# A change to a kernel

A Trainium2 kernel in raw Bass. Each change is traced through the code before it is run; then its result is given, and at the end why.

## The inputs

From the reference program:

~~~python
D_MODEL = 1024
BATCH = 1
SEQ = 512
DEPTH = 2
N_MIXERS = 2
N_HGRN_LAYERS = (DEPTH + 1) // 2
N_DSA_LAYERS = DEPTH // 2
HGRN_EXPAND = 128
HGRN_HEADS = D_MODEL // HGRN_EXPAND
HGRN_DK = HGRN_EXPAND
HGRN_DV = D_MODEL // HGRN_HEADS
HGRN_CHUNK = 32
ATT_HEADS = 16
ATT_HEAD_DIM = D_MODEL // ATT_HEADS
ATT_KV_HEADS = 2
ATT_GROUP = ATT_HEADS // ATT_KV_HEADS
IDX_HEADS = 8
IDX_HEAD_DIM = 64
TOPK_MAX = 256
Q_BLOCK = 128
DSA_SPLITS = (ATT_HEADS * ATT_HEAD_DIM, ATT_KV_HEADS * ATT_HEAD_DIM, ATT_KV_HEADS * ATT_HEAD_DIM,
              IDX_HEADS * IDX_HEAD_DIM, IDX_HEAD_DIM, IDX_HEADS)
DSA_IN_WIDTH = sum(DSA_SPLITS)
REL_BUCKETS = 32
REL_MAX_DIST = 128
D_FF = 2816
CONV_WIDTH = 3
EPS = 1e-6
NEG_BIG = -1e30
TINY = 1e-30
N_MIXERS_2 = 3
GRID_W = 64
N_HEADS = 16
HEAD_DIM = D_MODEL // N_HEADS
N_KV_HEADS = 4
ROPE_THETA = 10000.0
HY_ORDER = 2
HY_EMB_DIM = 33
HY_FILTER_WIDTH = 64
HY_FAST_DECAY = 0.3
HY_SLOW_DECAY = 1.5
HY_TARGET = 1e-2
S5_GROUP = 16
def setup_inputs(seed=0):
    out = dict(first_inputs(seed))
    for name, value in second_inputs(seed + 1).items():
        if name != "x":
            out[name + "_2"] = value
    return out
def setup_inputs(seed=0):
    import zlib
    import numpy as np
    out = dict(_drawn_inputs(seed))
    spreads = {}
    factors = {'rel_bias': 4.501,
     'ffn_conv_b': 3.834,
     'norm1_g_2': 4.652,
     'norm2_g_2': 6.547,
     'final_g_2': 2.957,
     'attn_q_gain_2': 8.0,
     'attn_k_gain_2': 8.0,
     'hy_conv_b_2': 4.749,
     'hy_f_b1_2': 4.105,
     'hy_f_b2_2': 3.017,
     'hy_f_freq_2': 8.0,
     'ffn_conv_b_2': 8.0}
    for name, (base, spread) in spreads.items():
        noise = np.random.default_rng([zlib.crc32(name.encode()), seed]).standard_normal(out[name].shape)
        drawn = base * np.exp(spread * noise) if base else spread * noise
        out[name] = __import__('jax').numpy.asarray(drawn.astype(out[name].dtype))
    for name, factor in factors.items():
        out[name] = (out[name] * factor).astype(out[name].dtype)
    return out
~~~

## The kernel

This version passes the check below. Parts that the changes do not touch are left out, as marked.

~~~python
import math
from contextlib import ExitStack
import numpy as np
import concourse.bass as bass
from concourse import mybir
F = mybir.dt.float32
R = mybir.dt.float32r
ALU = mybir.AluOpType
ACTF = mybir.ActivationFunctionType
AX_X = mybir.AxisListType.X
MUL, ADD, SUB = ALU.mult, ALU.add, ALU.subtract
L = 512
D = 1024
NT = D // 128
# ... lines 15 to 27 left out
STAT, OTHER, OB, HB = 7, 3, 3, 7
# ... lines 29 to 33 left out
UNITS = {"dsa": [(j, tt, 128 * (tt + 1)) for j in range(8) for tt in range(4)],
         "attn": [(j, tt, L) for j in range(8) for tt in range(4)]}
ALAG = 3
TBANK = (4, 7)
def logit_bank(u, e):
    return 2 * (u % 2) + e
# ... lines 40 to 46 left out
ADA = {0: (0, 0, 6), 1: (0, 6, 6), 2: (1, 0, 12)}
# ... lines 48 to 55 left out
    at = 0
# ... lines 57 to 66 left out
def shape_constants():
# ... lines 68 to 84 left out
    inv = (f32(1.0) / (f32(10000.0) ** (np.arange(n_freq, dtype=f32) / f32(n_freq)))).astype(f32)
    pos = np.arange(L)
    ang = np.concatenate([(pos // 64).astype(f32)[:, None] * inv, (pos % 64).astype(f32)[:, None] * inv], axis=1)
# ... lines 88 to 93 stand in the diff
    perm[i, i + 1] = 1.0
    c["perm"] = perm
    order = np.concatenate([np.arange(0, L, 2), np.arange(1, L, 2)])
# ... lines 97 to 115 left out
    def then_inc(self, sem, by):
        return self
# ... lines 118 to 122 left out
    def wait_ge(self, sem, value):
        if self.e is not None and self.seen.get(sem, 0) < value:
            self.seen[sem] = value
            self.e.wait_ge(sem, value)
    @property
    def matmul(self):
        return self.e.matmul if self.e else nothing
# ... lines 130 to 133 left out
    def activation(self):
        return self.e.activation if self.e else nothing
# ... lines 136 to 142 left out
    def tensor_tensor(self):
        return self.e.tensor_tensor if self.e else nothing
    @property
    def tensor_scalar(self):
        return self.e.tensor_scalar if self.e else nothing
    @property
    def scalar_tensor_tensor(self):
        return self.e.scalar_tensor_tensor if self.e else nothing
# ... lines 151 to 157 left out
    def reciprocal(self):
        return self.e.reciprocal if self.e else nothing
# ... lines 160 to 169 left out
    def memset(self):
        return self.e.memset if self.e else nothing
# ... lines 172 to 178 left out
    def mark(self, name, *events, by=1):
        self.total[name] = self.total.get(name, 0) + by
        for event in events:
            self.value[event] = (name, self.total[name])
        self.newest[name.split("_")[0]] = (name, self.total[name])
        return (self.handles[name] if self.handles else None), by
    def end(self, engine, stage):
        self.value["end", stage, engine] = self.newest[engine]
    def at(self, *event):
        if self.counted is None:
            return None, 0
        name, value = self.counted[event]
        return self.handles[name], value
# ... lines 192 to 197 left out
        placed, at = [], 0
# ... lines 199 to 262 left out
def build(nc, A, out):
    ctx = ExitStack()
    with ctx:
        names = [0]
# ... lines 267 to 273 stand in the diff
        wh = [sb([128, CW], R) for _ in range(NW)]
        wl = [sb([128, CW], R) for _ in range(NW)]
        vec = sb([128, NVEC])
        ident, ones = sb([128, 128]), sb([128, 128])
        quad = sb([128, 4, L])
# ... lines 279 to 284 stand in the diff
        cact = sb([128, 8])
# ... lines 286 to 291 left out
        with ExitStack() as st:
            H = Memory()
# ... lines 294 to 305 left out
        with ExitStack() as st:
            S = Memory()
# ... lines 308 to 324 left out
        with ExitStack() as st:
            T = Memory()
            T.q = sb([128, 8, L], stack=st)
# ... lines 328 to 334 stand in the diff
            T.PT = [sb([128, 4, L], stack=st), quad]
            T.mx, T.nm, T.sm, T.rs = (sb([128, 8], stack=st) for _ in range(4))
# ... lines 337 to 348 left out
        def v(name, i=0, n=1):
            a, m = VEC[name]
            assert i + n <= m
            return vec[:, a + i:a + i + n]
# ... lines 353 to 392 left out
        mark, at = signals.mark, signals.at
        def pe_program(pe):
            mark, at, end = signals.mark, signals.at, signals.end
            freed = [None] * 8
            def wait_bank(b):
                for event in freed[b] or ():
                    pe.wait_ge(*at(*event))
# ... lines 400 to 412 left out
            def project(sem, key, banks, done, then, tile=None, ready=None, rows=None, cols=(0, 1)):
                it = items[key]
                a, b = w_views(it)
                tile = tile or (lambda k: (hh[:, k, :], hl[:, k, :]))
                rows = rows or range(it["kt"])
                wait_weights(key)
                if rows[0] == 0:
                    for j in cols:
                        wait_bank(banks[j])
                for k in rows:
                    for event in ready(k):
                        pe.wait_ge(*at(*event))
                    for j in cols:
                        bk = banks[j]
                        c = slice(128 * j, 128 * j + 128)
                        last = k == it["kt"] - 1
                        m = product(ps[bk][:, :], [((a[:, k, c], b[:, k, c]), tile(k))], k == 0, last)
                        if last:
                            m.then_inc(*mark(sem, done[j], *([("used", key)] if j == 1 else [])))
                            freed[bk] = then[j]
# ... lines 433 to 441 left out
            def sums(bank, squares, first, last):
                for tt in range(4):
# ... lines 444 to 461 stand in the diff
                            wait_bank((STAT, OTHER)[i])
                        pe.wait_ge(*at("sq", r, i, j))
                        sums((STAT, OTHER)[i], (ht if i else sq)[j % 2], j == 0, j == NT - 1).then_inc(
                            *mark("pe_stat", ("sq_used", r, i, j), *([("stat", r, i)] if j == NT - 1 else [])))
# ... lines 466 to 472 stand in the diff
                        project(sem, keys[n], banks[n % 2], names, then, tile=tile, ready=ready, cols=(1,))
                    else:
                        project(sem, keys[n], banks[n % 2], names, then, tile=tile, ready=ready)
# ... lines 476 to 504 left out
            def hgrn():
# ... lines 506 to 550 left out
                def values(h):
                    i, hc = h % 2, slice(128 * h, 128 * h + 128)
                    wait_bank(OB)
                    for c in range(4):
                        for tt in range(4):
                            pe.wait_ge(*at("i", c, tt))
                    pe.wait_ge(*at("collect", h, 7))
                    pe.wait_ge(*at("collect", h, 8))
                    for s in range(2):
                        pe.matmul(ps[OB][:, 256:512], H.I[:, s, hc], H.SO[:, 256 * s:256 * s + 256], start=s == 0, stop=False, **kw)
                    pe.matmul(ps[OB][:, 128:256], H.I[:, 0, hc], H.SO[:, 512:640], start=False, stop=False, **kw)
                    pe.matmul(ps[OB][:, 384:512], H.I[:, 2, hc], H.SO[:, 640:768], start=False, stop=False, **kw).then_inc(
                        *mark("pe_hgrn", ("far_used", h)))
                    pe.wait_ge(*at("collect", h, 6))
                    pe.wait_ge(*at("collect", h, None))
                    for tt in range(4):
                        c = slice(128 * tt, 128 * tt + 128)
                        m = pe.matmul(ps[OB][:, c], H.I[:, tt, hc], H.S[i][:, c], start=False, stop=tt == 3, **kw)
                    m.then_inc(*mark("pe_hgrn", ("o_mm", h)))
                    freed[OB] = [("o", h)]
                def head_sums(h):
# ... lines 572 to 579 stand in the diff
                for h in range(8):
                    for i, n in enumerate(ORDER):
                        if h < 7 and i < NT:
# ... lines 583 to 587 left out
                        if i == 6 and h:
# ... lines 589 to 597 stand in the diff
                ready = lambda k: [("h", stage, k, "hi"), ("h", stage, k, "lo")]
                done, turns = [0], [0]
# ... lines 600 to 639 left out
            def attend(stage, logits, value, M):
# ... lines 641 to 653 left out
                def values(j):
                    b = OBANK[j % 2]
                    if j >= 2:
                        for part in ("hi", "lo"):
                            pe.wait_ge(*at("h", f"{stage}_o", j - 2, part))
                    else:
                        wait_bank(b)
                    for tt in range(4):
                        for e in range(2):
                            pe.wait_ge(*at("pt", stage, 4 * j + tt, e))
                    for s in range(4):
                        q0 = 128 * s if stage == "dsa" else 0
                        for e in range(2):
                            m = pe.matmul(ps[b][64 * e:64 * e + 64, q0:L], value(j, s), M.PT[e][:, s, q0:L], start=s == 0, stop=s == 3,
# ... lines 668 to 680 stand in the diff
                ready = lambda k: [("h", "dsa", k, "hi"), ("h", "dsa", k, "lo")]
                for c in range(2):
                    project("pe_dsa", ("dsa", "ix", c), (0, 1) if c else (2, 3), [("qi_mm", 2 * c + i) for i in range(2)],
# ... lines 684 to 740 left out
                residual("pe_dsa", 5, [("dsa", "out", j) for j in range(4)], ((2, 3), (4, 5)),
# ... lines 742 to 751 stand in the diff
                def rotate_middle(n):
                    b1, b2 = ((4, 5), (6, 7))[n % 2]
                    wait_bank(b1)
# ... lines 755 to 785 stand in the diff
                for g in range(2):
                    project("pe_attn", ("attn", "kk", g), (0, 1) if g else (2, 3), [("rot_mm", 2 * g + i) for i in range(2)],
                            [[("rot_sq", 2 * g + i)] for i in range(2)], ready=ready)
# ... lines 789 to 817 left out
            def hyena():
# ... lines 819 to 928 left out
                residual("pe_hy", 14, [("hy", "out", j) for j in range(4)], ((2, 3), (4, 5)),
# ... lines 930 to 936 stand in the diff
# ... lines 937 to 962 left out
        def act_program(act):
# ... lines 964 to 967 left out
            def split(number):
# ... lines 969 to 975 left out
                elif it["before"] is not None:
                    act.wait_ge(*at("used", by_number[it["before"]]["key"]))
# ... lines 978 to 986 stand in the diff
                    t = ht[j % 2]
# ... lines 988 to 990 left out
                    else:
                        act.wait_ge(*at("t", stage, j))
                        m = act.activation(hh[:, j, :], t[:, :], ACTF.Identity, bias=mod[:, shift + j:shift + j + 1])
                    m.then_inc(*mark("act_h", ("h", stage, j, "hi")))
# ... lines 995 to 1001 stand in the diff
                    act.activation(warm[:, :], eps[:, :], ACTF.Sqrt).then_inc(*mark("act_stat"))
                for i in ((0, 1) if gain else (0,)):
                    g = v("final_norm", j) if i else 1.0
                    act.wait_ge(*at("x", r, j))
                    dst = (ht if i else sq)[j % 2]
# ... lines 1007 to 1009 left out
            def residual(r, keys, stats=True, gain=False):
                for n in range(4):
                    if stats:
                        squares(r, 2 * n, gain)
                        squares(r, 2 * n + 1, gain)
                    if n < 3 or not stats:
                        ahead(keys[n])
# ... lines 1017 to 1031 left out
            def hgrn():
# ... lines 1033 to 1047 left out
                def head_inputs(h):
# ... lines 1049 to 1057 left out
                    act.copy(H.Q[i][:, :], ps[1][:, :]).then_inc(*mark("act_hgrn", ("q", h)))
                    act.wait_ge(*at("lb", 5))
# ... lines 1060 to 1066 stand in the diff
                        act.wait_ge(*at("far_used", h - 1))
                    dst, src = (H.SO[:, 0:512], slice(0, 512)) if n == 8 else (H.SO[:, 512:768], slice(0, 256))
                    act.copy(dst, ps[level_bank(h, n)][:, src]).then_inc(*mark("act_hgrn", ("collect", h, n)))
                head_inputs(0)
                ahead(("hgrn", "fq", 0))
                for h in range(8):
                    for i in range(len(ORDER)):
                        if h < 7 and i == 7:
# ... lines 1075 to 1080 stand in the diff
                    act.wait_ge(*at("o_mm", h))
                    if h >= 2:
                        act.wait_ge(*at("o2_sum", h - 2))
# ... lines 1084 to 1086 left out
                    else:
                        act.wait_ge(*at("h", "hgrn", 6 + h, "lo"))
# ... lines 1089 to 1099 stand in the diff
                if n not in ADA:
                    return
                layer, b0, blocks = ADA[n]
# ... lines 1103 to 1177 left out
            def dsa(before):
# ... lines 1179 to 1222 left out
                def soften(u, e):
                    j, tt, keys = UNITS["dsa"][u]
                    if tt == 0 and e == 0 and j < 7:
                        load_bias(j + 1)
                    P, c = S.P[2 * (u % 4) + e][:, 0:keys], 2 * (u % 4) + e
                    act.wait_ge(*at("max", "dsa", u))
                    act.activation(P, P, ACTF.Exp, bias=S.nm[:, c:c + 1], scale=1.0, accum_out=S.sm[:, c:c + 1]).then_inc(
                        *mark("act_dsa", ("exp", "dsa", u, e)))
                attend("dsa", S, soften)
# ... lines 1232 to 1238 stand in the diff
                shifted("attn", 0, ("ffn1", "down", len(GROUPS) - 1, 3))
            def attention(before):
                fence(before)
                waiting = []
                def rotate(n, b, gain):
# ... lines 1244 to 1248 left out
                    if n >= 2:
                        act.wait_ge(*at("rot_sum", n - 2))
# ... lines 1251 to 1257 stand in the diff
                for g in range(2):
# ... lines 1259 to 1264 left out
                for c in range(4):
                    turn([4 + 2 * c, 5 + 2 * c], (0, 1) if c % 2 else (2, 3), v("q_gain"))
# ... lines 1267 to 1275 stand in the diff
                end("act", "attn")
            def hyena(before):
# ... lines 1278 to 1359 left out
                for j in range(8):
# ... lines 1361 to 1365 left out
                    act.activation(hh[:, j, :], Y.u[:, j, :], ACTF.Copy).then_inc(*mark("act_h", ("h", "hy_o", j, "hi")))
# ... lines 1367 to 1380 stand in the diff
            hgrn()
            normalise("ffn0", 1, 1, ("hgrn", "out", 3))
# ... lines 1383 to 1396 left out
        def dve_program(dve):
# ... lines 1398 to 1401 left out
            def step(*name):
                return mark("dve_step", name)
# ... lines 1404 to 1413 left out
                    split_low(after)
# ... lines 1415 to 1423 stand in the diff
                    if j < NT:
# ... lines 1425 to 1431 stand in the diff
                        t, high = ht[k % 2], hh[:, k, :].bitcast(F)
# ... lines 1433 to 1438 left out
                            within()
# ... lines 1440 to 1446 stand in the diff
                dve.wait_ge(*at("mod", 2 if layer else 1))
                dve.tensor_scalar(g1c[:, :], mod[:, base + 8:base + 16], 1.0, None, ADD).then_inc(*step("g1", stage, 0))
# ... lines 1449 to 1452 left out
            def residual(r, banks, keys, scale=None, stats=True):
                for n in range(4):
                    for i in range(2):
                        j, b = 2 * n + i, banks[n % 2][i]
                        dve.wait_ge(*at("res", r, j))
                        dve.wait_ge(*at("x", r - 1, j))
                        if scale is None:
                            m = dve.tensor_tensor(x[:, j, :], x[:, j, :], ps[b][:, :], ADD)
                        else:
                            m = dve.scalar_tensor_tensor(x[:, j, :], ps[b][:, :], mod[:, scale + j:scale + j + 1], x[:, j, :], MUL, ADD)
                        m.then_inc(*mark("dve_x", ("x", r, j)))
                    if n < 3 or not stats:
                        ahead(keys[n])
# ... lines 1466 to 1472 left out
                    dve.tensor_copy(x[:, j, :], ps[j % 4][:, :]).then_inc(*mark("dve_x", ("x", 0, j)))
                split_low(0)
            def hgrn():
# ... lines 1476 to 1530 left out
                def head_output(h):
# ... lines 1532 to 1534 left out
                    dve.tensor_tensor(H.M[:, h, :], H.M[:, h, :], ht[i][:, :], MUL).then_inc(*mark("dve_hgrn", ("m_o", h)))
                    dve.wait_ge(*at("m_o", h))
# ... lines 1537 to 1543 stand in the diff
                    dve.tensor_scalar(H.P[i][:, :], H.P[i][:, :], lbt[:, 3, h:h + 1], lbt[:, 2, h:h + 1], MUL, ADD).then_inc(
# ... lines 1545 to 1547 left out
                    for k, n in enumerate(ORDER):
# ... lines 1549 to 1554 left out
                        if k == 4:
# ... lines 1556 to 1567 stand in the diff
                stage = f"ffn{n}"
                convs0, convs1, offset = conv_weights(n)
                r0, slot = FFN_R[n], 0
                scale = None if n < 2 else scale_of(stage)
# ... lines 1572 to 1630 left out
                if n in ADA:
                    layer, b0, blocks = ADA[n]
                    c0, width = 4 * b0, 4 * blocks
# ... lines 1634 to 1637 left out
            def attend(stage, M, soften):
                units = UNITS[stage]
                n, sem = len(units), f"dve_{stage}"
# ... lines 1641 to 1652 stand in the diff
# ... lines 1653 to 1655 left out
                        dve.tensor_copy(M.PT[1][:, 0:keys // 128, 128 * tt:128 * tt + 128],
# ... lines 1657 to 1662 stand in the diff
# ... lines 1663 to 1716 left out
            def end_and_modulated():
# ... lines 1718 to 1720 left out
                dve.tensor_tensor(g1c[:, :], g1c[:, :], v("norm1", 0, 8), MUL).then_inc(*step("g1", "attn", 1))
# ... lines 1722 to 1728 stand in the diff
                dve.wait_ge(*at("mean", "half"))
                dve.tensor_tensor(two, two, one, MUL).then_inc(*mark("dve_stat", ("mean", "attn")))
                dve.wait_ge(*at("rms", "attn"))
                dve.reciprocal(two, two).then_inc(*step("second"))
                dve.wait_ge(*at("second"))
                dve.scalar_tensor_tensor(two, two, 32.0, one, MUL, MUL).then_inc(*mark("dve_stat", ("inverse", "attn")))
                dve.wait_ge(*at("g1", "attn", 2))
# ... lines 1736 to 1749 stand in the diff
                            dve.wait_ge(*at(name))
                    if n >= 2:
                        dve.wait_ge(*at("rot", n - 2))
# ... lines 1753 to 1769 stand in the diff
# ... lines 1770 to 1773 left out
                        ahead(("attn", "v"))
# ... lines 1775 to 1787 stand in the diff
            def hyena(before):
# ... lines 1789 to 1874 left out
                    dve.tensor_tensor(dst[:, 2, :], e[:, 0:256], ps[bB][:, 0:256], SUB).then_inc(*step(name, "cos", i, ft))
# ... lines 1876 to 1945 left out
                    dve.tensor_tensor(hl[:, j, :], Y.u[:, j, :], hh[:, j, :].bitcast(F), SUB).then_inc(*mark("dve_h", ("h", "hy_o", j, "lo")))
# ... lines 1947 to 1949 left out
                dve.wait_ge(*at("h", "hy_o", 6, "hi"))
                dve.tensor_tensor(hl[:, 6, :], Y.u[:, 6, :], hh[:, 6, :].bitcast(F), SUB).then_inc(*mark("dve_h", ("h", "hy_o", 6, "lo")))
# ... lines 1952 to 1962 stand in the diff
# ... lines 1963 to 1982 left out
        def pool_program(pool):
# ... lines 1984 to 1987 left out
            def low(dst, src, high, sem, name):
                pool.wait_ge(*at(*name, "hi"))
                pool.tensor_tensor(dst, src, high.bitcast(F), SUB).then_inc(*mark(sem, (*name, "lo")))
# ... lines 1991 to 1996 stand in the diff
# ... lines 1997 to 2067 left out
        def sp_program(sp):
# ... lines 2069 to 2108 left out
            load("cadd", S.cadd[:, :], A["c_cadd"])
# ... lines 2110 to 2116 stand in the diff
            fence("ffn2")
# ... lines 2118 to 2202 left out
~~~

## The check

Each version is built for the chip and then run in the instruction-level simulator with its race detector on. The run must end, and the outputs must be finite and agree with the reference within bounds. A version can fail by a data race, a semaphore race, a deadlock, NaN or inf, wrong values, a read of memory that it has not written, or a refusal by the build. The simulator fills memory that was never written with NaN and refuses most reads of bytes that still belong to an earlier tile.

## Change 1, to the kernel above

~~~diff
--- before.py
+++ after.py
@@ -88,6 +88,8 @@
     pair = (np.arange(128) % 64) // 2
     c["cos"] = np.cos(ang).astype(f32)[:, pair].T
     c["sin"] = np.sin(ang).astype(f32)[:, pair].T
+    g = np.arange(128) // 64
+    c["pairs"] = (g[:, None] == np.arange(2)[None, :]).astype(f32)
     perm = np.zeros((128, 128), f32)
     i = np.arange(0, 128, 2)
     perm[i + 1, i] = -1.0
@@ -267,7 +269,10 @@
         def sb(shape, dt=F, stack=ctx):
             names[0] += 1
             return stack.enter_context(nc.sbuf_tensor(f"sb{names[0]}", list(shape), dt))
-        ps = [ctx.enter_context(nc.psum_tensor(f"ps{b}", [128, 512], F)) for b in range(8)]
+        banks8 = ctx.enter_context(nc.psum_tensor("ps", [128, 8, 512], F))
+        ps = [banks8[:, b, :] for b in range(8)]
+        FB = (4, 5, 6, 7)
+        factor, factor_2 = banks8[:, 4:8, 0:128], banks8[:, 4:8, 128:256]
         x = sb([128, NT, L])
         hh, hl = sb([128, NT, L], R), sb([128, NT, L], R)
         raw = [sb([128, CW]) for _ in range(NRAW)]
@@ -279,6 +284,7 @@
         sq, ht = ([quad[:, 2 * i + n, :] for n in range(2)] for i in range(2))
         rb = [sb([128, L]) for _ in range(2)]
         eps, warm = sb([128, 1]), sb([128, 1])
+        block_of = sb([128, 4])
         acc4 = sb([128, 1024])
         acc = [acc4[:, 512 * i:512 * i + 512] for i in range(2)]
         mod = sb([128, 96])
@@ -328,7 +334,8 @@
             T.kr = sb([128, 4, L], stack=st)
             T.V = sb([128, 4, 256], stack=st)
             T.cos, T.sin = sb([128, L], stack=st), sb([128, L], stack=st)
-            T.perm = sb([128, 128], stack=st)
+            T.perm, T.pairs = sb([128, 128], stack=st), sb([128, 2], stack=st)
+            T.rq, T.nrq = sb([128, 64], stack=st), sb([128, 64], stack=st)
             T.qg = [sb([128, L], stack=st) for _ in range(2)]
             T.t2 = [sb([128, L], stack=st) for _ in range(2)]
             T.P = [sb([128, L], stack=st) for _ in range(4)] + T.qg + T.t2
@@ -444,18 +451,18 @@
                     m = pe.matmul(ps[bank][32 * tt:32 * tt + 32, 0:128], ones[:, 0:32], squares[:, 128 * tt:128 * tt + 128],
                                   start=first, stop=last, skip_group_check=True)
                 return m
-            def spread(bank, i, name):
+            def spread(to, i, name):
                 pe.wait_ge(*at("inverse", *name))
                 for tt in range(4):
                     p = slice(32 * tt, 32 * tt + 32)
-                    if tt:
-                        pe.wait_ge(*at("spread", *name, tt - 1))
-                    pe.matmul(ps[bank][:, 128 * tt:128 * tt + 128], ones[p, :], rb[i][p, 0:128], start=True, stop=True,
-                              skip_group_check=True).then_inc(*mark("pe_stat", ("spread", *name, tt), *([("spread", *name)] if tt == 3 else [])))
+                    wait_bank(FB[tt])
+                    m = pe.matmul(ps[FB[tt]][:, to:to + 128], ones[p, :], rb[i][p, 0:128], start=True, stop=True, skip_group_check=True)
+                m.then_inc(*mark("pe_stat", ("spread", *name)))
             def normalise(stage, i):
-                spread(STAT, i, (stage,))
-                freed[STAT] = [("t", stage, 7)]
-            def residual(sem, r, keys, banks, ready, tile=None, stats=True, gain=False):
+                spread(0, i, (stage,))
+                for b in FB:
+                    freed[b] = [("t", stage, 7)]
+            def residual(sem, r, keys, banks, ready, tile=None, stats=True, gain=False, amid=None):
                 def squared(j):
                     for i in ((0, 1) if gain else (0,)):
                         if j == 0:
@@ -466,7 +473,11 @@
                 for n in range(4):
                     names = [("res", r, 2 * n + i) for i in range(2)]
                     then = [[("x", r, 2 * n + i)] for i in range(2)]
-                    if stats and n == 3:
+                    if amid and n == 0:
+                        project(sem, keys[n], banks[n % 2], names, then, tile=tile, ready=ready, rows=range(NT - 1))
+                        amid()
+                        project(sem, keys[n], banks[n % 2], names, then, tile=tile, ready=ready, rows=(NT - 1,))
+                    elif stats and n == 3:
                         project(sem, keys[n], banks[n % 2], names, then, tile=tile, ready=ready, cols=(0,))
                         squared(4)
                         squared(5)
@@ -572,8 +583,11 @@
                     wait_bank(HB)
                     pe.wait_ge(*at("o2", h))
                     sums(HB, sq[h % 2], True, True).then_inc(*mark("pe_hgrn", ("o2_sum", h)))
+                    freed[HB] = [("rms", "head", h)]
                 def head_spread(h):
-                    spread(HB, (h + 1) % 2, ("head", h))
+                    pe.wait_ge(*at("diagonal", h))
+                    wait_bank(HB)
+                    pe.matmul(ps[HB][:, :], ones[:, :], rb[1][:, :], start=True, stop=True).then_inc(*mark("pe_stat", ("spread", "head", h)))
                     freed[HB] = [("m", h)]
                 head(0, None)
                 n_level = 0
@@ -589,9 +603,8 @@
                             head_spread(h - 1)
                     values(h)
                 head_sums(7)
-                head_spread(7)
                 residual("pe_hgrn", 1, [("hgrn", "out", j) for j in range(4)], ((2, 3), (4, 5)),
-                         lambda k: [("h", "mix", k, "hi"), ("h", "mix", k, "lo")])
+                         lambda k: [("h", "mix", k, "hi"), ("h", "mix", k, "lo")], amid=lambda: head_spread(7))
                 end("pe", "hgrn")
             def ffn(n):
                 stage, sem = f"ffn{n}", "pe_ffn"
@@ -668,13 +681,13 @@
                                           skip_group_check=True)
                     m.then_inc(*mark(sem, ("value", stage, j)))
                 for i in range(n + ALAG + 1):
+                    u = i - ALAG - 1
+                    if u >= 0 and u % 4 == 3:
+                        values(u // 4)
                     if 0 <= i - ALAG < n:
                         turn(i - ALAG)
                     if i < n:
                         logits(i).then_inc(*mark(sem, ("logits", stage, i)))
-                    u = i - ALAG - 1
-                    if u >= 0 and u % 4 == 3:
-                        values(u // 4)
                 for j in (6, 7):
                     freed[OBANK[j % 2]] = [("h", f"{stage}_o", j, "hi"), ("h", f"{stage}_o", j, "lo")]
             def dsa():
@@ -742,10 +755,11 @@
                          lambda k: [("h", "dsa_o", k, "hi"), ("h", "dsa_o", k, "lo")])
                 end("pe", "dsa")
             def end_and_modulated():
-                spread(STAT, 1, ("attn",))
-                freed[STAT] = [("t", "attn", 7)]
-                spread(OTHER, 0, ("final",))
-                freed[OTHER] = [("x", 9, 7)]
+                freed[OTHER] = [("mean", "attn")]
+                spread(0, 1, ("attn",))
+                spread(128, 0, ("final",))
+                for b in FB:
+                    freed[b] = [("t", "attn", 7), ("x", 9, 7)]
             def attention():
                 ready = lambda k: [("h", "attn", k, "hi"), ("h", "attn", k, "lo")]
                 waiting = dict(middle=[], end=[])
@@ -755,31 +769,37 @@
                     for name in ("cos", "sin", "perm"):
                         pe.wait_ge(*at(name))
                     pe.wait_ge(*at("rot_sq", n))
-                    for e in range(2):
-                        for half in range(2):
-                            p = 64 * e + 32 * half
-                            m = pe.matmul(ps[b1][p:p + 32, 0:256], ones[64 * e:64 * e + 64, 0:32], sq[n % 2][64 * e:64 * e + 64, 256 * half:256 * half + 256],
-                                          start=True, stop=True, skip_group_check=True)
+                    if n < 4:
+                        for e in range(2):
+                            for half in range(2):
+                                p = 64 * e + 32 * half
+                                m = pe.matmul(ps[b1][p:p + 32, 0:256], ones[64 * e:64 * e + 64, 0:32],
+                                              sq[n % 2][64 * e:64 * e + 64, 256 * half:256 * half + 256], start=True, stop=True, skip_group_check=True)
+                    else:
+                        pe.wait_ge(*at("pairs"))
+                        for tt in range(4):
+                            m = pe.matmul(ps[b1][:, 2 * tt:2 * tt + 2], sq[n % 2][:, 128 * tt:128 * tt + 128], T.pairs[:, :], start=True, stop=True,
+                                          skip_group_check=True)
                     m.then_inc(*mark("pe_attn", ("rot_sum", n)))
+                    freed[b1] = [("rms", "rot", n)]
                     pe.wait_ge(*at("rot_g", n))
                     wait_bank(b2)
                     pe.matmul(ps[b2][:, :], T.perm[:, :], T.qg[n % 2][:, :], start=True, stop=True).then_inc(*mark("pe_attn", ("rot_perm", n)))
                     freed[b2] = [("rot_sin", n)]
                 def rotate_end(n):
-                    b1 = ((4, 5), (6, 7))[n % 2][0]
                     pe.wait_ge(*at("inverse", "rot", n))
-                    for half in range(2):
-                        if half:
-                            pe.wait_ge(*at("spread", "rot", n, 0))
+                    for half, b in enumerate(((4, 5), (6, 7))[n % 2]):
+                        wait_bank(b)
                         for e in range(2):
                             p = slice(64 * e + 32 * half, 64 * e + 32 * half + 32)
-                            m = pe.matmul(ps[b1][64 * e:64 * e + 64, 256 * half:256 * half + 256], ones[p, 0:64], rb[n % 2][p, 0:256],
+                            m = pe.matmul(ps[b][64 * e:64 * e + 64, 0:256], ones[p, 0:64], rb[n % 2][p, 0:256],
                                           start=True, stop=True, skip_group_check=True)
-                        m.then_inc(*mark("pe_stat", ("spread", "rot", n, half), *([("spread", "rot", n)] if half else [])))
-                    freed[b1] = [("rot", n)]
+                        freed[b] = [("rot", n)]
+                    m.then_inc(*mark("pe_stat", ("spread", "rot", n)))
                 def turn(new):
                     for n in waiting["end"]:
-                        rotate_end(n)
+                        if n < 4:
+                            rotate_end(n)
                     for n in waiting["middle"]:
                         rotate_middle(n)
                     waiting["end"], waiting["middle"] = waiting["middle"], new
@@ -930,7 +950,7 @@
                          lambda k: [("h", "hy_o", k, "hi"), ("h", "hy_o", k, "lo")])
                 end("pe", "hy")
             def finish():
-                spread(STAT, 1, ("final2",))
+                spread(0, 1, ("final2",))
                 for tt in range(4):
                     for half in range(2):
                         b = (2 * tt + half) % 4
@@ -978,9 +998,9 @@
                 act.activation(wh[w][:, 0:n], raw[it["r"]][:, 0:n], ACTF.Copy).then_inc(*mark("act_hi", ("hi", it["key"])))
             def ahead(key):
                 split(items[key]["i"] + NW)
-            def rms(i, bank, n, done, name, width=128):
+            def rms(dst, bank, n, done, name):
                 act.wait_ge(*at(*done))
-                act.activation(rb[i][:, 0:width], ps[bank][:, 0:width], ACTF.Sqrt, bias=eps[:, 0:1], scale=1024.0 / n).then_inc(
+                act.activation(dst, ps[bank][:, 0:dst.shape[1]], ACTF.Sqrt, bias=eps[:, 0:1], scale=1024.0 / n).then_inc(
                     *mark("act_stat", ("rms", *name)))
             def shifted(stage, shift, then=None):
                 for j in range(NT):
@@ -995,7 +1015,7 @@
                 if then:
                     ahead(then)
             def normalise(stage, i, r, then, shift=None):
-                rms(i, STAT, D, ("stat", r, 0), (stage,))
+                rms(rb[i][:, 0:128], STAT, D, ("stat", r, 0), (stage,))
                 shifted(stage, shift, then)
             def squares(r, j, gain):
                 if j == 4:
@@ -1060,7 +1080,19 @@
                     act.wait_ge(*at("k_raw", h))
                     act.activation(H.K[i][:, :], H.K[i][:, :], ACTF.Copy, scale=lbt[:, 3, h:h + 1]).then_inc(*mark("act_hgrn", ("k", h)))
                 def head_rms(h):
-                    rms((h + 1) % 2, HB, 128, ("o2_sum", h), ("head", h))
+                    rms(rb[0][:, 128 * (h % 2):128 * (h % 2) + 128], HB, 128, ("o2_sum", h), ("head", h))
+                def head_diagonal(h):
+                    act.wait_ge(*at("inverse", "head", h))
+                    act.wait_ge(*at("block_of"))
+                    if h:
+                        act.wait_ge(*at("spread", "head", h - 1))
+                    for tt in range(4):
+                        act.activation(rb[1][:, 128 * tt:128 * tt + 128], rb[0][:, 128 * (h % 2):128 * (h % 2) + 128], ACTF.Copy,
+                                       scale=block_of[:, tt:tt + 1]).then_inc(*mark("act_stat", ("diagonal", h)))
+                def mix_high(j):
+                    act.wait_ge(*at("m", j))
+                    act.wait_ge(*at("used", ("hgrn", "fq", 7)))
+                    act.activation(hh[:, j, :], H.M[:, j, :], ACTF.Copy).then_inc(*mark("act_h", ("h", "mix", j, "hi")))
                 def collect(h, n):
                     act.wait_ge(*at("scores", h, n))
                     if h:
@@ -1075,6 +1107,10 @@
                             head_inputs(h + 1)
                         if i == 3 and h:
                             head_rms(h - 1)
+                        if i == 5 and h:
+                            head_diagonal(h - 1)
+                        if h == 7 and i < 6:
+                            mix_high(i)
                     collect(h, 7)
                     collect(h, 8)
                     i = h % 2
@@ -1089,11 +1125,10 @@
                     act.activation(ht[i][:, :], ps[OB][:, :], ACTF.Copy, scale=v("gate_norm")).then_inc(*mark("act_hgrn", ("o", h)))
                     if h < 7:
                         ahead(("hgrn", "fq", h + 1))
+                mix_high(6)
                 head_rms(7)
-                act.wait_ge(*at("spread", "head", 7))
-                for j in range(NT):
-                    act.wait_ge(*at("m", j))
-                    act.activation(hh[:, j, :], H.M[:, j, :], ACTF.Copy).then_inc(*mark("act_h", ("h", "mix", j, "hi")))
+                head_diagonal(7)
+                mix_high(7)
                 residual(1, [("hgrn", "out", j) for j in range(4)])
                 end("act", "hgrn")
             def ada_load(n, slot):
@@ -1232,7 +1267,7 @@
                 residual(5, [("dsa", "out", j) for j in range(4)])
                 end("act", "dsa")
             def end_and_modulated():
-                rms(0, STAT, D, ("stat", 8, 0), ("final",))
+                rms(rb[0][:, 0:128], STAT, D, ("stat", 8, 0), ("final",))
                 act.wait_ge(*at("mean", "attn"))
                 act.activation(rb[1][:, 0:128], rb[1][:, 0:128], ACTF.Sqrt, bias=eps[:, 0:1], scale=1024.0 * 1024.0 / D).then_inc(
                     *mark("act_stat", ("rms", "attn")))
@@ -1251,7 +1286,7 @@
                     act.activation(sq[i][:, :], ps[b][:, :], ACTF.Square).then_inc(*mark("act_attn", ("rot_sq", n)))
                 def turn(new, banks, gain):
                     for n in waiting:
-                        rms(n % 2, ((4, 5), (6, 7))[n % 2][0], 64, ("rot_sum", n), ("rot", n), 256)
+                        rms(rb[n % 2][:, 0:256] if n < 4 else T.rq[:, 8 * n - 32:8 * n - 24], ((4, 5), (6, 7))[n % 2][0], 64, ("rot_sum", n), ("rot", n))
                     waiting[:] = new
                     for i, n in enumerate(new):
                         rotate(n, banks[i], gain)
@@ -1267,9 +1302,10 @@
                     ahead(("attn", "q", c))
                 turn([], None, None)
                 def soften(u, e):
-                    c = 2 * (u % 4) + e
+                    j, tt, keys = UNITS["attn"][u]
+                    c, q = 2 * (u % 4) + e, 8 * j + 2 * tt + e
                     act.wait_ge(*at("max", "attn", u))
-                    act.activation(T.P[c][:, :], ps[logit_bank(u, e)][:, :], ACTF.Exp, bias=T.nm[:, c:c + 1], scale=0.125,
+                    act.activation(T.P[c][:, :], ps[logit_bank(u, e)][:, :], ACTF.Exp, bias=T.nm[:, c:c + 1], scale=T.rq[:, q:q + 1],
                                    accum_out=T.sm[:, c:c + 1]).then_inc(*mark("act_attn", ("exp", "attn", u, e), ("logits_read", "attn", u, e)))
                 attend("attn", T, soften)
                 residual(10, [("attn", "out", j) for j in range(4)])
@@ -1367,14 +1403,14 @@
                 residual(14, [("hy", "out", j) for j in range(4)])
                 end("act", "hy")
             def finish():
-                rms(1, STAT, D, ("stat", 17, 0), ("final2",))
+                rms(rb[1][:, 0:128], STAT, D, ("stat", 17, 0), ("final2",))
                 fence("ffn3")
                 for tt in range(4):
                     act.wait_ge(*at("out_turned", tt, 0))
                     act.copy(ot[:, tt, 0:512], ps[(2 * tt) % 4][:, :]).then_inc(*mark("act_end", ("out", tt, 0)))
             begin()
             end("act", "begin")
-            rms(0, STAT, D, ("stat", 0, 0), ("hgrn",))
+            rms(rb[0][:, 0:128], STAT, D, ("stat", 0, 0), ("hgrn",))
             split(1)
             shifted("hgrn", None)
             split(2)
@@ -1415,9 +1451,11 @@
             def low(dst, src, high, sem, name):
                 dve.wait_ge(*at(*name, "hi"))
                 dve.tensor_tensor(dst, src, high.bitcast(F), SUB).then_inc(*mark(sem, (*name, "lo")))
-            def inverse(i, name, width=128):
+            def inverse(t, name):
                 dve.wait_ge(*at("rms", *name))
-                dve.reciprocal(rb[i][:, 0:width], rb[i][:, 0:width]).then_inc(*mark("dve_stat", ("inverse", *name)))
+                dve.reciprocal(t, t).then_inc(*mark("dve_stat", ("inverse", *name)))
+            def blocks(t):
+                return t.rearrange("p (t q) -> p t q", t=4)
             def shifted(stage, r, gain, shift, then=None, within=None):
                 dve.wait_ge(*at("spread", stage))
                 for j in range(NT + 1):
@@ -1425,7 +1463,7 @@
                         dve.wait_ge(*at("x", r, j))
                         if j >= 2:
                             dve.wait_ge(*at("h", stage, j - 2, "lo"))
-                        dve.scalar_tensor_tensor(ht[j % 2][:, :], x[:, j, :], gain(j), ps[STAT][:, :], MUL, MUL).then_inc(*mark("dve_h", ("t", stage, j)))
+                        dve.scalar_tensor_tensor(blocks(ht[j % 2]), blocks(x[:, j, :]), gain(j), factor, MUL, MUL).then_inc(*mark("dve_h", ("t", stage, j)))
                     if j:
                         k = j - 1
                         dve.wait_ge(*at("h", stage, k, "hi"))
@@ -1440,7 +1478,7 @@
                 if then:
                     ahead(then)
             def normalise(stage, i, r, gain, shift=None, then=None, within=None):
-                inverse(i, (stage,))
+                inverse(rb[i][:, 0:128], (stage,))
                 shifted(stage, r, gain, shift, then, within)
             def modulated(stage, i, r, layer, gain, first, then):
                 base = 48 * layer + 8 * first
@@ -1537,7 +1575,7 @@
                     dve.wait_ge(*at("spread", "head", h))
                     dve.tensor_tensor(H.M[:, h, :], H.M[:, h, :], ps[HB][:, :], MUL).then_inc(*mark("dve_hgrn", ("m", h)))
                 def head_inverse(h):
-                    inverse((h + 1) % 2, ("head", h))
+                    inverse(rb[0][:, 128 * (h % 2):128 * (h % 2) + 128], ("head", h))
                 for h in range(8):
                     i = h % 2
                     dve.wait_ge(*at("f", h))
@@ -1556,12 +1594,14 @@
                             ahead(("hgrn", "fq", h))
                         if k == 6 and h:
                             head_output(h - 1)
+                        if h == 7 and k > 3:
+                            low(hl[:, k - 4, :], H.M[:, k - 4, :], hh[:, k - 4, :], "dve_h", ("h", "mix", k - 4))
                     for n in ORDER[-LAG:]:
                         collect(h, n)
+                low(hl[:, 6, :], H.M[:, 6, :], hh[:, 6, :], "dve_h", ("h", "mix", 6))
                 head_inverse(7)
                 head_output(7)
-                for j in range(NT):
-                    low(hl[:, j, :], H.M[:, j, :], hh[:, j, :], "dve_h", ("h", "mix", j))
+                low(hl[:, 7, :], H.M[:, 7, :], hh[:, 7, :], "dve_h", ("h", "mix", 7))
                 residual(1, ((2, 3), (4, 5)), [("hgrn", "out", j) for j in range(4)])
                 end("dve", "hgrn")
             def ffn(n, before):
@@ -1641,12 +1681,6 @@
                 def finish(j):
                     low(hl[:, j, :], ps[OBANK[j % 2]][:, :], hh[:, j, :], "dve_h", ("h", f"{stage}_o", j))
                 for i in range(n + ALAG + 1):
-                    u = i - 1
-                    if 0 <= u < n:
-                        c = slice(2 * (u % 4), 2 * (u % 4) + 2)
-                        for e in range(2):
-                            dve.wait_ge(*at("exp", stage, u, e))
-                        dve.reciprocal(M.rs[:, c], M.sm[:, c]).then_inc(*mark(sem, ("rs", stage, u)))
                     u = i - ALAG
                     if 0 <= u < n:
                         j, tt, keys = units[u]
@@ -1657,6 +1691,12 @@
                                         ps[TBANK[1]][:, 0:keys].rearrange("p (s q) -> p s q", q=128)).then_inc(*mark(sem, ("pt", stage, u, 1)))
                     if i < n:
                         soften(i)
+                    u = i - 1
+                    if 0 <= u < n:
+                        c = slice(2 * (u % 4), 2 * (u % 4) + 2)
+                        for e in range(2):
+                            dve.wait_ge(*at("exp", stage, u, e))
+                        dve.reciprocal(M.rs[:, c], M.sm[:, c]).then_inc(*mark(sem, ("rs", stage, u)))
                     u = i - ALAG - 1
                     if u >= 0 and u % 4 == 3:
                         finish(u // 4)
@@ -1722,7 +1762,7 @@
                 dve.wait_ge(*at("g1", "attn", 1))
                 dve.tensor_tensor(g1c[:, :], g1c[:, :], v("final_norm", 0, 8), MUL).then_inc(*step("g1", "attn", 2))
                 one, two = (rb[i][:, 0:128] for i in range(2))
-                inverse(0, ("final",))
+                inverse(one, ("final",))
                 dve.wait_ge(*at("inverse", "final"))
                 dve.wait_ge(*at("stat", 8, 1))
                 dve.tensor_tensor(two, one, ps[OTHER][:, 0:128], MUL).then_inc(*step("mean", "half"))
@@ -1736,14 +1776,22 @@
                 shifted("attn", 8, lambda j: g1c[:, j:j + 1], 0, ("ffn1", "down", len(GROUPS) - 1, 3))
                 dve.wait_ge(*at("spread", "final"))
                 for j in range(NT):
-                    dve.scalar_tensor_tensor(x[:, j, :], x[:, j, :], v("final_norm", j), ps[OTHER][:, :], MUL, MUL).then_inc(*mark("dve_x", ("x", 9, j)))
+                    dve.scalar_tensor_tensor(blocks(x[:, j, :]), blocks(x[:, j, :]), v("final_norm", j), factor_2, MUL, MUL).then_inc(*mark("dve_x", ("x", 9, j)))
             def attention(before):
                 fence(before)
                 waiting = dict(middle=[], end=[])
                 def rotate_middle(n):
                     i = n % 2
                     b2 = ((4, 5), (6, 7))[i][1]
-                    inverse(i, ("rot", n), 256)
+                    if n < 4:
+                        inverse(rb[i][:, 0:256], ("rot", n))
+                    else:
+                        r, nr = (t[:, 8 * n - 32:8 * n - 24] for t in (T.rq, T.nrq))
+                        inverse(r, ("rot", n))
+                        dve.wait_ge(*at("inverse", "rot", n))
+                        dve.tensor_scalar(nr, r, -4.0, None, MUL).then_inc(*mark("dve_attn", ("factor_q", n)))
+                        dve.wait_ge(*at("factor_q", n))
+                        dve.tensor_scalar(r, r, 4.0, None, MUL).then_inc(*mark("dve_attn", ("factor_q", n)))
                     dve.wait_ge(*at("rot_perm", n))
                     if n == 0:
                         for name in ("cos", "sin", "perm"):
@@ -1753,17 +1801,21 @@
                     dve.tensor_tensor(T.t2[i][:, :], ps[b2][:, :], T.sin[:, :], MUL).then_inc(*mark("dve_attn", ("rot_sin", n)))
                     dve.tensor_tensor(T.qg[i][:, :], T.qg[i][:, :], T.cos[:, :], MUL).then_inc(*mark("dve_attn", ("rot_cos", n)))
                     dve.wait_ge(*at("rot_cos", n))
-                    dve.tensor_tensor(T.t2[i][:, :], T.t2[i][:, :], T.qg[i][:, :], ADD).then_inc(*mark("dve_attn", ("rot_t", n)))
+                    if n < 4:
+                        dve.tensor_tensor(T.t2[i][:, :], T.t2[i][:, :], T.qg[i][:, :], ADD).then_inc(*mark("dve_attn", ("rot_t", n)))
+                    else:
+                        dve.tensor_tensor(T.q[:, n - 4, :], T.t2[i][:, :], T.qg[i][:, :], ADD).then_inc(*mark("dve_attn", ("rot_t", n), ("rot", n)))
                 def rotate_end(n):
                     i = n % 2
-                    b1 = ((4, 5), (6, 7))[i][0]
-                    dst = T.kr[:, n, :] if n < 4 else T.q[:, n - 4, :]
                     dve.wait_ge(*at("rot_t", n))
                     dve.wait_ge(*at("spread", "rot", n))
-                    dve.tensor_tensor(dst, T.t2[i][:, :], ps[b1][:, :], MUL).then_inc(*mark("dve_attn", ("rot", n)))
+                    wide = banks8[:, 4 + 2 * i:6 + 2 * i, 0:256]
+                    two = lambda t: t.rearrange("p (a q) -> p a q", a=2)
+                    dve.tensor_tensor(two(T.kr[:, n, :]), two(T.t2[i][:, :]), wide, MUL).then_inc(*mark("dve_attn", ("rot", n)))
                 def turn(new):
                     for n in waiting["end"]:
-                        rotate_end(n)
+                        if n < 4:
+                            rotate_end(n)
                     for n in waiting["middle"]:
                         rotate_middle(n)
                     waiting["end"], waiting["middle"] = waiting["middle"], new
@@ -1775,13 +1827,16 @@
                 turn([])
                 turn([])
                 def soften(u):
+                    j, tt, keys = UNITS["attn"][u]
                     c = 2 * (u % 4)
                     dve.wait_ge(*at("logits", "attn", u))
                     for e in range(2):
                         dve.tensor_reduce(T.mx[:, c + e:c + e + 1], ps[logit_bank(u, e)][:, :], AX_X, ALU.max).then_inc(
                             *mark("dve_attn", ("mx", "attn", u, e)))
                     dve.wait_ge(*at("mx", "attn", u, 1))
-                    dve.tensor_scalar(T.nm[:, c:c + 2], T.mx[:, c:c + 2], -0.125, None, MUL).then_inc(*mark("dve_attn", ("max", "attn", u)))
+                    dve.wait_ge(*at("factor_q", 4 + j))
+                    dve.tensor_tensor(T.nm[:, c:c + 2], T.mx[:, c:c + 2], T.nrq[:, 8 * j + 2 * tt:8 * j + 2 * tt + 2], MUL).then_inc(
+                        *mark("dve_attn", ("max", "attn", u)))
                 attend("attn", T, soften)
                 residual(10, ((2, 3), (4, 5)), [("attn", "out", j) for j in range(4)], scale_of("attn"))
                 end("dve", "attn")
@@ -1952,11 +2007,11 @@
                 residual(14, ((2, 3), (4, 5)), [("hy", "out", j) for j in range(4)], scale_of("hy"))
                 end("dve", "hy")
             def finish():
-                inverse(1, ("final2",))
+                inverse(rb[1][:, 0:128], ("final2",))
                 dve.wait_ge(*at("spread", "final2"))
                 for j in range(NT):
                     dve.wait_ge(*at("x", 17, j))
-                    dve.scalar_tensor_tensor(x[:, j, :], x[:, j, :], v("final2", j), ps[STAT][:, :], MUL, MUL).then_inc(*mark("dve_x", ("x", 18, j)))
+                    dve.scalar_tensor_tensor(blocks(x[:, j, :]), blocks(x[:, j, :]), v("final2", j), factor, MUL, MUL).then_inc(*mark("dve_x", ("x", 18, j)))
                 fence("ffn3")
                 for tt in range(4):
                     dve.wait_ge(*at("out_turned", tt, 1))
@@ -1991,6 +2046,12 @@
             def begin():
                 pool.memset(ones[:, :], 1.0).then_inc(*mark("pool_begin", ("ones",)))
                 pool.memset(eps[:, :], 1024 * EPS).then_inc(*mark("pool_begin", ("eps",)))
+                pool.wait_ge(*at("eps"))
+                pool.memset(block_of[:, :], 0.0).then_inc(*mark("pool_begin", ("no_block",)))
+                pool.wait_ge(*at("no_block"))
+                for tt in range(4):
+                    pool.memset(block_of[32 * tt:32 * tt + 32, tt:tt + 1], 1.0).then_inc(*mark("pool_begin", ("block_of",)))
+                pool.wait_ge(*at("block_of"))
             def hgrn():
                 fence("begin")
                 pool.wait_ge(*at("scratch"))
@@ -2110,7 +2171,7 @@
             w1 = items["attn", "kk", 0]["i"]
             weights(w0 + 6, w1 + 6)
             fence("ffn1")
-            for name, t in (("cos", T.cos), ("sin", T.sin), ("perm", T.perm)):
+            for name, t in (("cos", T.cos), ("sin", T.sin), ("perm", T.perm), ("pairs", T.pairs)):
                 load(name, t[:, :], A[f"c_{name}"])
             w2 = items["hy", "in", 0]["i"]
             weights(w1 + 6, w2 + 6)
~~~

### Trace

1. The hunks in diff order.
- Constants add `pairs`.
- PSUM becomes one tensor `banks8`, with views `factor` (banks 4-7, columns 0:128) and `factor_2` (columns 128:256).
- `block_of`, `T.pairs`, `T.rq`, `T.nrq` are new in SBUF.
- PE `spread` writes one block per bank 4-7. `normalise` frees those banks. `residual` gains `amid`.
- `head_spread` becomes one 128-row matmul from `rb[1]`, and head 7's moves into `amid`.
- PE `attend` calls `values` before `turn`. `end_and_modulated` uses the same four banks twice.
- PE rotation has a q branch (n >= 4) with `T.pairs` and no spread. k spreads use two banks.
- ACT `rms` takes a destination, and `head_diagonal` and `mix_high` are new. The attention exp scale comes from `T.rq`.
- DVE `inverse` takes a tile, and `x` and `ht` are passed through `blocks` to match the factors. The lows of mix are interleaved and the reciprocal in `attend` moves later. `rotate_middle` makes `T.rq` and `T.nrq` under `factor_q`. `soften` multiplies by `T.nrq`.
- Pool memsets `block_of`. SP loads `pairs`.

2. `spread`: for tt = 0..3 the matmul takes rows 32tt..32tt+31 and writes `ps[FB[tt]][:, to:to + 128]`. Each row tile has its own bank, so the Trainium skill's PSUM page, which warns of two row tiles writing one bank, is respected without the removed waits. The increment rides on the fourth matmul. The TensorE page says matmuls complete in program order, so it covers the other three. `STAT` is bank 7: the spread waits on `inverse`, which waits on `rms`, the reader of bank 7. That overwrite is closed.

3. Scale: each sum is replicated on 32 partitions, so a ones matmul over 32 rows gives 32 times the inverse. For heads, `head_diagonal` copies `rb[0]` into block tt, masked by `block_of[:, tt]`. A 128-row sum then has 32 live rows, the same factor. `block_of` is zeroed, waited on by `no_block`, then set in four quadrants. The event `block_of` is marked four times, and both waits on it come after the fourth. ACT waits for `("spread", "head", h - 1)` before it rewrites `rb[1]`. Closed.

4. Does `amid` make a circle? PE needs `("h","mix",0..6)` for rows 0..6. ACT supplies 0..5 in head 7's loop and 6 before `head_rms(7)`. DVE supplies low 6 before `head_inverse(7)`. `head_sums(7)` is issued before the projection. Then `head_spread(7)` meets the diagonal, and row 7 follows. `mix_high` waits for `("used", ("hgrn","fq",7))` before it overwrites `hh`. No circle. The length of `ORDER` is left out; lows 0..5 need ten entries.

5. `attend` reordering: at i = u+4 PE runs `values`, needing `pt` of 4j+3 = u, which ACT (e = 0) and DVE (e = 1) made in their iteration u+3. At i = 7 that is u = 3, already turned at i = 6. DVE's order is pt(i-3), soften(i), rs(i-1). soften(i) needs logits(i), whose banks need, in attn, exp(i-2), which needs max(i-2), and in dsa DVE's own reduce in soften(i-2). No circle.

6. `end_and_modulated` on PE issues `spread(0, 1, ("attn",))` then `spread(128, 0, ("final",))`, both over banks 4-7. DVE is released by `("spread", "attn")` and reads `factor` in all four banks. Is the second group held back from that read? It waits on `inverse final`, met earlier because `inverse attn` depends on it, and on `wait_bank(FB[tt])`, whose `freed` lists predate both spreads. Nothing orders PE's writes of columns 128:256 against DVE's reads of columns 0:128. The bytes are disjoint, but the PSUM page says two engines on one bank and quadrant at once collide whatever the columns. This is an exposure that depends on timing or on how the detector counts a bank.

7. q rotation shapes: for n >= 4, four matmuls write `ps[b1][:, 2*tt:2*tt+2]`, eight columns in all. `rms` writes `T.rq[:, 8n-32:8n-24]`. Unit (j, tt), e reads `8*j + 2*tt + e` with n = 4+j, so the indices agree. The factor 4.0 is 32 × 0.125, the sign of `T.nrq` is right, and a positive per-query factor preserves the max. `T.pairs` is loaded under `pairs` and waited on. Operands are legal.

8. q rotation events: DVE for n = 4 runs
`dve.tensor_scalar(nr, r, -4.0, ...).then_inc(*mark("dve_attn", ("factor_q", n)))`
`dve.wait_ge(*at("factor_q", n))`
`dve.tensor_scalar(r, r, 4.0, ...).then_inc(*mark("dve_attn", ("factor_q", n)))`.
Which count does the middle wait use? `mark` does `self.value[event] = (name, self.total[name])`, so a second mark of one event overwrites the first. `at` reads `self.counted[event]`, filled by a complete counting pass, as forward waits between programs need. Say `dve_attn` stands at T. The first instruction raises it to T+1 and the second would raise it to T+2, and the recorded value of `("factor_q", 4)` is T+2. The wait between them asks for T+2 while only T+1 can have arrived.

9. Can anything else lift it? Every printed mark of `dve_attn` is in DVE's own program, and DVE is stopped at this wait. The wrapper's `seen` skips a wait only if that value or a larger one was already waited on, and T+2 lies in the future. Repeated events elsewhere (`block_of`, `diagonal`) are waited on only after their last mark, so they escape. Here the instruction that would satisfy the wait sits behind it in the same queue. PE and ACT later need `rot_sin` and `max`, so all stop. The setup line of `counted` is left out, but `at` cannot serve forward waits any other way.

10. k rotation: banks b1 and b2 are waited through `("rms","rot",n)` and `("rot_sin",n)`, then freed by `("rot", n)` after DVE reads `wide`. Each bank holds one half, with row tiles at different output quadrants. It closes.

11. Weighing: the self-wait at n = 4 is met on every schedule, in the first q rotation. The unordered sharing of banks 4-7 in step 6 comes earlier in the program, but rests on timing or on a bank-level check, with disjoint bytes. The forecast is that the run stops with DVE waiting for its own next increment; a bank conflict report is the runner-up.

Verdict before the run: it deadlocks (chance of passing: 4 in 100).

### Result

The version failed with a data race.

~~~text
PsumBankConflict: PSUM bank conflict (core 0): DVE READ(ps) and the earlier PE WRITE(ps) both use PSUM bank 4, partitions 0-31, and nothing orders them: the earlier instruction is PE instruction #6059 and engine DVE is only synchronized with PE instructions through #6058.
Prior Instruction I-16464 :  PE Matmult out=[dt.float32@ps_set+2176:[[4096, 128], [1, 128]]] in=[dt.float32@sb17_set:[[512, 32], [1, 128]], dt.float32@sb15_set:[[128, 32], [1, 128]]] start_tensor_calc=True stop_tensor_calc=True tile_size=(32, 128) tile_position=(0, 0) 
Current Instruction I-6570 : DVE TensorScalarPtr wait:S[dve_x]>=65 out=[dt.float32@sb16_set+1024:[[2048, 128], [1, 512]]] in=[dt.float32@sb1_set:[[4096, 128], [1, 512]], dt.float32@sb25_set:[[8, 128], [1, 1]], dt.float32@ps_set+2048:[[4096, 128], [512, 4], [1, 128]]] op0=AluOpType.mult reverse0=False op1=AluOpType.mult reverse1=False apply_transpose=False is_tensor_scalar_addr=False is_scalar_tensor_tensor=True is_tensor_tensor_scan=False negate_second_output=False  update:S[dve_h]++1
~~~

## Trying a fix

Step 6 found it: PE #6059 is the first "final" matmul (2176 is bank 4, column 128), DVE only reached #6058, the last "attn" one. DVE must await both spreads before reading. The `factor_q` self-wait of steps 8 and 9 needs its own event.

~~~diff
--- before.py
+++ after.py
@@ -1774,6 +1774,6 @@
                 dve.scalar_tensor_tensor(two, two, 32.0, one, MUL, MUL).then_inc(*mark("dve_stat", ("inverse", "attn")))
                 dve.wait_ge(*at("g1", "attn", 2))
+                dve.wait_ge(*at("spread", "final"))
                 shifted("attn", 8, lambda j: g1c[:, j:j + 1], 0, ("ffn1", "down", len(GROUPS) - 1, 3))
-                dve.wait_ge(*at("spread", "final"))
                 for j in range(NT):
                     dve.scalar_tensor_tensor(blocks(x[:, j, :]), blocks(x[:, j, :]), v("final_norm", j), factor_2, MUL, MUL).then_inc(*mark("dve_x", ("x", 9, j)))
@@ -1790,6 +1790,6 @@
                         inverse(r, ("rot", n))
                         dve.wait_ge(*at("inverse", "rot", n))
-                        dve.tensor_scalar(nr, r, -4.0, None, MUL).then_inc(*mark("dve_attn", ("factor_q", n)))
-                        dve.wait_ge(*at("factor_q", n))
+                        dve.tensor_scalar(nr, r, -4.0, None, MUL).then_inc(*mark("dve_attn", ("factor_nq", n)))
+                        dve.wait_ge(*at("factor_nq", n))
                         dve.tensor_scalar(r, r, 4.0, None, MUL).then_inc(*mark("dve_attn", ("factor_q", n)))
                     dve.wait_ge(*at("rot_perm", n))
~~~

The earlier wait covers all eight spread matmuls, and PE's second group needs only `inverse final` and older bank releases, so no circle arises. With `factor_nq` the middle wait asks for T+1, which has been issued, and `factor_q` still names the last write of `T.rq`. No space is added. The remaining risk is a third fault in the rotation or in `attend`, where left-out lines set bank releases that the change may no longer match. Chance of passing: 77 in 100.

The patched version passed the check.

The pass confirms that the two edits together are enough for the check; no chip ran the patched version. The moved wait cures the race, and gives up only DVE's reading of `factor` while PE still writes `factor_2`. "DVE must await both spreads before reading" is too strong: PE could instead hold its second spread until `("t", "attn", 7)`. No run tested the moved wait alone, so the deadlock stays read from the code.

## Why change 1 failed

The Trainium skill's PSUM page decides the case: two engines on one bank and quadrant at the same time collide whatever the columns, with error 1004 and mostly wrong reads. A chip would be harmed when the two accesses overlap in time, which nothing in the change prevents; no chip ran it.

Before the change the attn spread wrote `ps[STAT]` and the final spread `ps[OTHER]`. Those were different banks, so the late wait was enough.

The trace in hindsight. Step 6 had the exact pair and rule. It went wrong in calling the conflict "an exposure that depends on timing or on how the detector counts a bank". The check's race detector looks for a missing order, and step 6 had itself written that "Nothing orders PE's writes".

Step 11 then ranked the self-wait first because it is met on every schedule, and treated the unordered pair as only possible. The missing order is just as fixed by the program. DVE runs `end_and_modulated` before `attention`, so the bank pair is met first, as step 11 itself said.

The deadlock of steps 8 and 9 is a second fault that the printed code supports. The failing run stopped before it, and the patched version marks and waits on `("factor_nq", n)` instead, so no run showed it.

To carry over. When a change puts two groups of matmuls into the same PSUM banks and quadrants, even at different columns, check that the reader of the first group also waits for the second group's last write, or that the second waits for the reader. Rank such an unordered pair by where the program meets it, ahead of a later deadlock.
